# A change to a kernel

A Trainium2 kernel in raw Bass. Each change is traced through the code before it is run; then its result is given, and at the end why.

## The inputs

From the reference program:

~~~python
D_MODEL = 1024
BATCH = 1
SEQ = 512
DEPTH = 1
D_MIX = D_MODEL
D_REC = D_MIX // 2
D_ATT = D_MIX - D_REC
N_LRU_BLOCKS = 8
LRU_BLOCK = D_REC // N_LRU_BLOCKS
LRU_C = 8.0
CONV_WIDTH = 4
HEAD_DIM = 64
N_HEADS = D_ATT // HEAD_DIM
DILATED_PATTERNS = ((128, 1), (512, 4), (2048, 16))
ROPE_THETA = 10000.0
NORM_EPS = 1e-6
NEG_INF = -1e30
D_IN_PROJ = 2 * D_REC + 4 * D_ATT
SPLIT_IDX = (D_REC, 2 * D_REC, 2 * D_REC + D_ATT, 2 * D_REC + 2 * D_ATT, 2 * D_REC + 3 * D_ATT)
GRID_W = 64
CTX_LEN = 256
N_BRANCH = 3
BRANCH_WIDTH = D_MODEL // 2
POOL_WINDOWS = (2, 4, 8, 16)
POOL_GROUPS = len(POOL_WINDOWS)
POOL_GROUP_DIM = BRANCH_WIDTH // POOL_GROUPS
DIFF_HEAD_DIM = 64
DIFF_HEADS = BRANCH_WIDTH // (2 * DIFF_HEAD_DIM)
DIFF_V_DIM = 2 * DIFF_HEAD_DIM
DIFF_QK_WIDTH = DIFF_HEADS * 2 * DIFF_HEAD_DIM
DIFF_V_WIDTH = DIFF_HEADS * DIFF_V_DIM
ROPE_AXIS_FREQS = DIFF_HEAD_DIM // 4
Q_BLOCK = 128
RWKV_HEAD = 64
RWKV_HEADS = BRANCH_WIDTH // RWKV_HEAD
DECAY_LORA = 64
def setup_inputs(seed=0):
    out = dict(first_inputs(seed))
    for name, value in second_inputs(seed + 1).items():
        if name != "x":
            out[name + "_2"] = value
    return out
def setup_inputs(seed=0):
    import zlib
    import numpy as np
    out = dict(_drawn_inputs(seed))
    spreads = {}
    factors = {'conv_b': 3.531,
     'b_rg_a': 8.0,
     'b_rg_x': 8.0,
     'norm1_g_2': 4.24,
     'norm2_g_2': 3.234,
     'pool_scale_2': 3.405,
     'q_norm_g_2': 8.0,
     'k_norm_g_2': 8.0,
     'lambda_qk_2': 4.548,
     'subln_g_2': 27.596,
     'decay_w2_2': 6.55,
     'aaa_a0_2': 2.711,
     'aaa_a2_2': 3.628,
     'k_k_2': 22.417,
     'k_a_2': 3.399,
     'gn_w_2': 43.028,
     'gn_b_2': 64.0}
    for name, (base, spread) in spreads.items():
        noise = np.random.default_rng([zlib.crc32(name.encode()), seed]).standard_normal(out[name].shape)
        drawn = base * np.exp(spread * noise) if base else spread * noise
        out[name] = jnp.asarray(drawn.astype(out[name].dtype))
    for name, factor in factors.items():
        out[name] = (out[name] * factor).astype(out[name].dtype)
    return out
~~~

## The kernel

This version passes the check below. Parts that the changes do not touch are left out, as marked.

~~~python
import math
from contextlib import ExitStack
import numpy as np
import concourse.bass as bass
from concourse import mybir
F = mybir.dt.float32
I32 = mybir.dt.int32
U32 = mybir.dt.uint32
ALU = mybir.AluOpType
ACT = mybir.ActivationFunctionType
AX = mybir.AxisListType.X
D = 1024
S = 512
# ... lines 14 to 24 left out
COL_SPEC = [
    ("c", 8), ("c2", 8), ("cc", 8), ("conv_w", 16), ("conv_b", 4), ("b_a", 4), ("b_x", 4), ("lam", 4),
    ("norm_rec", 4), ("qn", 1), ("kn", 1), ("mu0", 15), ("mu1", 15), ("w0", 8), ("a0", 8), ("k_k", 4),
# ... lines 28 to 66 left out
class Line:
# ... lines 68 to 72 left out
    def wait_ge(self, *tokens):
        for sem, value in tokens:
            if value > self.seen.get(id(sem), 0):
                self.seen[id(sem)] = value
                self.e.wait_ge(sem, value)
    def then_inc(self, *name):
        if not self.chain:
            self.ins.then_inc(self.sem, 1)
            self.n += 1
        assert self.dry or self.at[name] == self.n, name
        assert not self.dry or name not in self.at, name
        self.at[name] = self.n
        return self
    def mark(self, *name):
        self.at[name] = self.n
    def last(self):
        return self.sem, self.n
# ... lines 90 to 105 left out
    def scatter(self, dst, idx, src, signal):
        self.e.indirect_dma_start(dst, bass.IndirectOffsetOnAxis(ap=idx, axis=0), src, None).then_inc(*signal)
    def tt(self, out, a, b, op):
        self.begins()
        return self.ends(self.e.tensor_tensor(out, a, b, op))
# ... lines 111 to 142 left out
    def act(self, out, a, func, **kw):
        self.begins()
        return self.ends(self.e.activation(out, a, func, **kw))
    def mm(self, out, lhs, rhs, start, stop):
        return self.ends(self.e.matmul(out, lhs, rhs, start=start, stop=stop))
    def tr(self, out, a, ident):
        return self.ends(self.e.transpose(out, a, ident))
class Psum:
# ... lines 151 to 155 left out
    def take(self, ring, *name):
        i = self.turn.get(ring, 0)
        self.turn[ring] = i + 1
        banks = ring[i % len(ring)]
        banks = banks if isinstance(banks, tuple) else (banks,)
        tokens = [t for b in banks if self.who[b] is not None for t in self.freed.get(self.who[b], ())]
        for b in banks:
            self.who[b] = name
        if len(banks) == 1:
            self.place[name] = self.tile[:, banks[0], :]
        else:
            self.place[name] = self.tile[:, banks[0]:banks[-1] + 1, :].rearrange("p a b -> p (a b)")
        return tokens
    def __getitem__(self, name):
        return self.place[name if isinstance(name, tuple) else (name,)]
    def free(self, token, *name):
        self.freed[name] = (token,)
# ... lines 173 to 214 left out
        self.before = {c: order[n - len(bufs)] for n, c in enumerate(order) if n >= len(bufs)}
# ... lines 216 to 223 left out
def build(nc, T_):
# ... lines 225 to 240 left out
    with ctx:
        A_ = ctx.enter_context(nc.sbuf_tensor("arena", [128, NCOL], F))
        PSUM = ctx.enter_context(nc.psum_tensor("psum", [128, 8, 512], F))
        def sem(n):
            return ctx.enter_context(nc.semaphore(n))
        T, V, A, G, Y = Line(sem("s_pe"), False), Line(sem("s_dve"), True), Line(sem("s_act"), True), \
            Line(sem("s_pool"), True), Line(sem("s_sp"), False)
        ps = Psum(PSUM)
# ... lines 249 to 283 left out
        VN, GB = [ar.get(2048, t=4, s=512) for _ in range(2)]
# ... lines 285 to 300 left out
        small = ar.get(64)
        mark2 = ar.top
        TB = ar.get(NROPE)
        RP = {n: TB[:, a:b] for n, (a, b) in ROPES.items()}
        PW, lqb, SUB = ar.get(512, g=4, d=128), ar.get(256), ar.get(512)
        mark3 = ar.top
        PP = ar.get(4 * 528, m=4, s=528)
        pt = [ar.get(528) for _ in range(2)]
        B0 = ar.get(2048, m=4, s=512)
        QD, KD, VD = ar.get(2048, m=4, s=512), ar.get(3072, m=4, s=768), ar.get(3072, t=6, s=512)
        tmd = [ar.get(512) for _ in range(4)]
        B1, st2 = ar.get(2048, m=4, s=512), ar.get(64)
        Pm2 = [ar.get(768) for _ in range(2)]
        over = Arena(A_, mark3 + 4 * 528 + 2 * 528 + 2048, mark3)
        Pm = [[over.get(768) for _ in range(2)] for _ in range(2)] + [Pm2]
        AT = [over.get(768) for _ in range(2)]
        ATN = [tmd[0], tmd[1]]
        ar.top = mark2
        R, K, VR = ar.get(2048, m=4, s=512), ar.get(3072, m=4, s=768), ar.get(3072, t=6, s=512)
        WL, AL, SG, KK = ar.get(768), ar.get(768), ar.get(512), ar.get(3072, m=4, s=768)
        YS = ar.get(2048, t=4, s=512)
        W2, A2, G2 = ar.get(512), ar.get(512), ar.get(512)
        mk_top = ar.top
        MK = ar.get(NMASK)
        IRK, COEF, STG, ka1 = ar.get(32, m=4, h=8), ar.get(32, t=4, h=8), ar.get(64), ar.get(4)
        MM = {n: MK[:, a:b] for n, (a, b) in MASKS.items()}
        mark4 = ar.top
        PR, vt, kt = [ar.get(772) for _ in range(2)], [ar.get(768) for _ in range(2)], [ar.get(768) for _ in range(2)]
        m01 = ar.get(16)
        ar.top = mark4
        GW, GBi, B2 = K[:, :, 0:128], K[:, :, 128:256], R
        def place(first, w, **dims):
            for r in (*first, ar):
                if r.top + w <= r.n:
                    return r.get(w, **dims)
            raise AssertionError("no room")
        own = [[Arena(A_, 12288, 4096), Arena(A_, mark0 + 8192, mark0 + 4096)],
               [Arena(A_, 4096, 0), Arena(A_, mark0 + 4096, mark0), Arena(A_, base + 2048, base)]]
        class Rec:
            def __init__(self, d):
                g_ = lambda w, **dims: place(own[d], w, **dims)
                self.GB, self.GK = [[g_(1024, h=8, n=128) for _ in range(2)] for _ in range(2)]
                self.AR = [g_(1024, m=4, j=2, s=128) for _ in range(2)]
                self.KB = g_(1024, j=2, m=4, s=128)
                self.KNB = [g_(1024, j=2, n=512) for _ in range(2)]
                self.TT = [g_(512, h=8, n=64) for _ in range(2)]
                self.TI, self.XB = [g_(512, h=8, n=64) for _ in range(2)]
                self.sig, self.ag, self.L = [g_(512, m=4, s=128) for _ in range(3)]
                self.e2, self.ex = self.sig, self.L
                self.Lr = g_(520, c=8, t=65)
                self.MP = [g_(256, m=4, v=64) for _ in range(4)]
                self.X0, self.SA = g_(512), g_(512)
                self.DD = [ar.get(8, m=4, c=2) for _ in range(3)]
# ... lines 354 to 361 stand in the diff
        assert b01_top >= mark4
        ar.top = b01_top
        B01, MG = ar.get(4096, b=2, m=4, s=512), ar.get(4096, m=8, s=512)
        gt = [MK[:, 512 * i:512 * (i + 1)] for i in range(4)]
        br = [B01[:, 0], B01[:, 1], B2]
        ar.top = mark2 + 10240
        GP, GM = [ar.get(32, t=4, e=8) for _ in range(2)]
        GI, TIx = [ar.get(32, U32, t=4, e=8) for _ in range(2)]
        TV = ar.get(32, t=4, e=8)
        RT = ar.get(4 * 36, t=4, e=36)
        EQ, LE, E1, E2, IN, RK, Q_, QP, DM = [ar.get(128, t=4, e=32) for _ in range(9)]
        EF, DF, Gg = [ar.get(8, t=4, e=2) for _ in range(3)]
        grp, sm_, pg, dif, exd, g1_, g2_ = [ar.get(4) for _ in range(7)]
        gex = ar.get(16, t=4, e=4)
        OVi, OVx, cnt, ov, o1, onesr = [ar.get(32) for _ in range(6)]
        EID, EB = ar.get(16), ar.get(32)
        SUM = ar.get(160, t=5, e=32)
        DI, TOK, IDX = ar.get(8, I32, t=4, e=2), ar.get(4, I32), ar.get(NB, I32)
        keep = ar.top
        assert keep == mark2 + 10240 + SMALL, keep - mark2 - 10240
        rowA, gs2, sh2, n2 = [ar.get(1024) for _ in range(4)]
        sq3 = n2
        WRT = ar.get(288, k=8, e=36)
        assert ar.top <= mk_top
        ar.top = mark2 + 2048
        ht3 = [ar.get(1024) for _ in range(4)]
        tt_ = [ar.get(512) for _ in range(2)]
        ar.top = mark2 + 8192
        YO = [ar.get(1024) for _ in range(2)]
        ar.top = keep
        rest = [ar.get(4096) for _ in range(2)]
        assert ar.top == b01_top
        ar.top += 4096
        rest += [ar.get(4096), HT.rearrange("p k s -> p (k s)")]
        ar.top = mark2
        XG = [ar.get(1024) for _ in range(2)]
        XT = [ar.get(1024, k=8, s=128) for _ in range(2)]
        SGm, AC = [ar.get(512) for _ in range(2)], [ar.get(512) for _ in range(2)]
        ACT_T = [ar.get(512, k=4, s=128) for _ in range(2)]
        rowC = ar.get(1024)
        assert ar.top <= mark2 + 8192
        j0 = len(MAIN_CHUNKS) % 3
        ebufs = [wbufs[j0], B01.rearrange("p b m s -> p (b m s)"), wbufs[(j0 + 1) % 3], wbufs[(j0 + 2) % 3], *rest]
        def used(n):
            return [c for p in range(n + 1) for c in [(p, q) for q in range(4 if p < n else 0)] + [(p - 1, q) for q in (4, 5) if p]]
        WE = Stream(ebufs, [dma(f"we{i}") for i in range(8)], used(NP))
        WO = Stream(ebufs[0:6], [dma(f"wo{i}") for i in range(6)], used(NO))
        y12 = [[ebufs[i // 2][:, 1024 * (2 * (i % 2) + j):1024 * (2 * (i % 2) + j + 1)] for j in range(2)] for i in range(4)]
        hl = lambda k: HT[:, k, :]
        hc = lambda k: HCT[:, k, :]
        wk = lambda c: W.buf(c).rearrange("p (k n) -> p k n", k=8)
        wq = lambda c: W.buf(c).rearrange("p (k n) -> p k n", k=4)
        c4 = lambda n: slice(128 * n, 128 * n + 128)
# ... lines 415 to 434 left out
        def turn8(name, n, h, ring):
            for half in range(2):
                T.wait_ge(*ps.take(ring, name, n, half))
# ... lines 438 to 441 left out
        def turn8_act(name, n, dst, i):
            A.wait_ge(T[name, n, 0])
            A.act(dst[:, 0:4, c4(i)], q4(ps[name, n, 0]), ACT.Copy).then_inc(name, n, 0)
            ps.free(A.last(), name, n, 0)
        def turn8_dve(name, n, dst, i):
            V.wait_ge(T[name, n, 1])
            V.cp(dst[:, 4:8, c4(i)], q4(ps[name, n, 1])).then_inc(name, n, 1)
# ... lines 449 to 470 left out
        def pre_scalar():
            def row(j):
# ... lines 473 to 475 left out
                A.act(mrow[j % 3], ps["mr", j], ACT.Copy).then_inc("mr", j)
# ... lines 477 to 552 left out
        def proj1_scalar():
# ... lines 554 to 556 left out
            for c, m in PROJ1:
# ... lines 558 to 561 left out
                if c == 6:
                    A.act(XA[:, m, 4:516], b, ACT.Copy).then_inc("xa", m)
                    ps.free(A.last(), "p1", c, m)
                elif c == 7:
                    A.act(GA[:, m, :], b, ACT.Sigmoid).then_inc("ga", m)
                elif c == 10:
                    A.act(VN[:, m, :], b, ACT.Copy).then_inc("v1", m)
                    ps.free(A.last(), "p1", c, m)
                else:
                    A.act(GB[:, m, :], b, ACT.Sigmoid).then_inc("gb", m)
        def proj1_vector():
# ... lines 573 to 602 left out
            for c, m in PROJ1:
# ... lines 604 to 607 left out
                if c in (7, 11):
                    g = (GA if c == 7 else GB)[:, m, :]
# ... lines 610 to 617 left out
        def ada_tensor(j, q, ring):
            c, M = ada_chunk(j), ada_m(j)
            if q < 2:
                if q == 0:
                    T.wait_ge(W.landed(c), *ps.take(ring, "ada", j))
# ... lines 623 to 626 left out
            T.wait_ge(d_bias["bias"], A["adp", j], *ps.take(ring, "ads", j))
# ... lines 628 to 631 left out
        def ada_scalar(j, q):
            if q == 1:
# ... lines 634 to 638 left out
                A.act(mrow[j % 3], ps["ada", j], ACT.Copy).then_inc("adp", j)
                ps.free(A.last(), "ada", j)
            if q == 2:
                A.wait_ge(T["ads", j])
                A.act(mrow[j % 3][0:ada_m(j), :], ps["ads", j][0:ada_m(j), :], ACT.Copy).then_inc("ada", j)
                ps.free(A.last(), "ads", j)
        def ada_gpsimd(j):
            dst = mods1[j * 512:(j + 1) * 512].unsqueeze(0) if j < 6 else mods2[:, (j - 6) * 512:(j - 5) * 512]
            G.wait_ge(A["ada", j])
            G.dma(dst, mrow[j % 3][0:ada_m(j), :], d_mod[j % 3].up("mod", j))
# ... lines 649 to 659 left out
        def lru_tensor():
# ... lines 661 to 667 left out
            T.wait_ge(*ps.take(LBANK, "rs"))
            for m in range(4):
                T.wait_ge(A["rsq", m])
                T.mm(ps["rs"], ones, tm[m % 2], m == 0, m == 3).then_inc("rs", m)
            return steps
        def lru_scalar():
# ... lines 674 to 676 left out
            for m in range(4):
# ... lines 678 to 684 left out
                A.wait_ge(V["ms", m])
                A.act(tm[3], tm[3], ACT.Sqrt).then_inc("ms", m)
# ... lines 687 to 689 left out
            for m in range(4):
                if m > 1:
                    A.wait_ge(T["rs", m - 2])
                A.act(tm[m % 2], XC[:, m, :], ACT.Square).then_inc("rsq", m)
            A.wait_ge(T["rs", 3])
            A.act(tm[2], ps["rs"], ACT.Sqrt, bias=eps[:, 0:1], scale=1.0 / 512).then_inc("rsr")
            ps.free(A.last(), "rs")
            return steps
        def lru_vector():
# ... lines 699 to 714 left out
            for m in range(4):
# ... lines 716 to 724 left out
                V.stt(tm[3], tm[3], 2.0, tm[4], ALU.mult, ALU.mult).then_inc("ms", m)
                V.tt(tm[1], tm[1], xc, ALU.mult)
                V.wait_ge(A["ms", m])
# ... lines 728 to 769 left out
        def att_scalar(steps):
            for x in range(len(IT1) + 3):
# ... lines 772 to 780 left out
                if 0 <= x - 2 < len(IT1):
# ... lines 782 to 785 left out
                    A.act(PTb[(x - 2) % 2][:, 0:n], ps["pt1", x - 2][:, 0:n], ACT.Copy).then_inc("pt1", x - 2)
# ... lines 787 to 795 left out
        def att_vector():
# ... lines 797 to 801 left out
            for x in range(len(IT1) + 3):
# ... lines 803 to 813 left out
                if 0 <= x - 3 < len(IT1) and IT1[x - 3][1] == 7:
# ... lines 815 to 824 left out
                    V.tt(y, y, GB[:, i, :], ALU.mult).then_inc("yg", i)
# ... lines 826 to 872 left out
        def out1_scalar():
# ... lines 874 to 877 left out
            for i in range(4):
# ... lines 879 to 883 left out
                A.act(msb[i % 2][:, 0:512], ps["mix", i, 0], ACT.Copy).then_inc("mix", i)
# ... lines 885 to 981 left out
        def proj2_scalar():
            def normed(n, m):
# ... lines 984 to 986 left out
                elif n != "q":
# ... lines 988 to 996 left out
            for n, m in TILES2:
                if n == "pool":
                    A.wait_ge(T["p2", n, m], V["pz"])
                    A.act(PP[:, m, 8:520], ps["p2", n, m], ACT.Copy).then_inc("pool", m)
# ... lines 1001 to 1005 left out
                elif n == "v":
                    A.wait_ge(T["p2", n, m])
                    A.act(VD[:, m, :], ps["p2", n, m], ACT.Copy).then_inc("v2", m)
# ... lines 1009 to 1014 left out
        def proj2_vector():
            def pooled(m):
# ... lines 1017 to 1021 left out
                while step < w:
                    dst = pt[j % 2]
                    n2_ = n - step
                    V.tt(dst[:, 0:n2_], src[:, 0:n2_], src[:, step:step + n2_], ALU.add)
                    src, n, step, j = dst, n2_, step * 2, j + 1
                o, dst = 8 - w // 2, pt[j % 2]
                V.wait_ge(d_tb["sub"])
                V.tt(dst[:, 0:512], src[:, o:o + 512], RP["cnt"][:, m * 512:(m + 1) * 512], ALU.mult)
                V.tt(dst[:, 0:512], dst[:, 0:512], u[:, 8:520], ALU.subtract).then_inc("pool", m)
# ... lines 1031 to 1034 left out
            def normed(n, m):
# ... lines 1036 to 1039 left out
                V.stt(raw, ps["p2", n, m][:, 0:w], P["qn" if n == "q" else "kn"], sq, ALU.mult, ALU.mult).then_inc("nrm", n, m)
# ... lines 1041 to 1074 left out
        def diff_tensor():
# ... lines 1076 to 1081 left out
            for x in range(NX + 3):
                if x < NX:
                    i, h = IT2[x]
                    for mp in range(2):
                        T.wait_ge(*ps.take(SPAIR, "s2", x, mp))
                        b, r = ps["s2", x, mp], slice(64 * mp, 64 * mp + 64)
                        T.mm(b[:, 0:512], QD[r, h, c4(i)], KD[r, h, 0:512], True, True)
                        T.mm(b[:, 512:768], QD[r, h, c4(i)], KD[r, h, 512:768], True, True).then_inc("s2", x, mp)
# ... lines 1090 to 1106 left out
        def diff_scalar():
            A.wait_ge(T["end2"], V["end2"], d_br["b0"])
            for x in range(NX + 3):
                if x < NX:
                    o = 4 * (x % 2)
                    for mp in range(2):
                        A.wait_ge(V["m2", x, mp])
                        if x > 2:
                            A.wait_ge(T["pt2", x - 3])
                        A.act(Pm[x % 3][mp], ps["s2", x, mp][:, 0:768], ACT.Exp, bias=st2[:, o + mp:o + mp + 1],
                              scale=0.125, accum_out=st2[:, 8 + o + mp:9 + o + mp]).then_inc("e2", x, mp)
                        ps.free(A.last(), "s2", x, mp)
                if 0 <= x - 2 < NX:
# ... lines 1120 to 1122 left out
                    A.act(AT[(x - 2) % 2], ps["pt2", x - 2][:, 0:768], ACT.Copy).then_inc("pt2", x - 2)
                    ps.free(A.last(), "pt2", x - 2)
                if 0 <= x - 3 < NX and IT2[x - 3][1] == 3:
# ... lines 1126 to 1132 left out
                    A.act(y, ps["o2", i], ACT.Copy)
# ... lines 1134 to 1138 left out
        def diff_vector():
# ... lines 1140 to 1143 left out
            for x in range(NX + 3):
                if x < NX:
                    o = 4 * (x % 2)
                    for mp in range(2):
                        s = st2[:, o + mp:o + mp + 1]
                        V.wait_ge(T["s2", x, mp])
                        if x > 1:
                            V.wait_ge(A["e2", x - 2, mp])
                        V.red(s, ps["s2", x, mp][:, 0:768], ALU.max)
                        V.ts(s, s, -0.125, None, ALU.mult).then_inc("m2", x, mp)
# ... lines 1154 to 1179 left out
        def proj3_gpsimd():
            G.wait_ge(*end3())
            for dst, n in ((W2, "decay_w2"), (A2, "aaa_a2"), (G2, "gate_w2"), (MK, "masks")):
                G.dma(dst, T_[n], d_rw.up(n))
# ... lines 1184 to 1220 left out
        def proj3_scalar():
            def values(fi):
                for hf in range(2):
                    n = 4 - 2 * hf
                    A.wait_ge(T["vt", fi, hf])
                    A.act(VR[:, 4 * hf:4 * hf + n, c4(fi - 8)], ps["vt", fi, hf][:, 0:n * 128].rearrange("p (q s) -> p q s", q=n),
                          ACT.Copy)
# ... lines 1228 to 1241 left out
            for c, m, fi in TILES3:
                if fi > 1:
                    A.wait_ge(V["sh", fi - 2])
                if has_c(fi):
                    A.wait_ge(T["p3c", fi])
                    A.act(PR[fi % 2][:, 1:257], ps["p3c", fi][:, 0:256], ACT.Copy)
# ... lines 1248 to 1250 left out
                A.act(PR[fi % 2][:, 258:770], ps["p3", fi], ACT.Copy).then_inc("p3", fi)
# ... lines 1252 to 1263 left out
        def proj3_vector():
# ... lines 1265 to 1281 left out
            for c, m, fi in TILES3:
# ... lines 1283 to 1286 left out
                elif fi < 8:
                    dl, dc = K[:, fi - 4, 256:768], K[:, fi - 4, 0:256]
                elif fi < 12:
                    dl, dc = v_[:, 256:768], v_[:, 0:256]
                elif fi < 14:
# ... lines 1292 to 1298 left out
                for dst, o, n in ((dl, 258, 512), (dc, 1, 256)):
                    if dst is not None:
                        V.ts(dst, pr[:, o:o + n], m01[:, fi:fi + 1], None, ALU.mult)
                        V.stt(dst, pr[:, o - 1:o - 1 + n], P["mu0"][:, fi:fi + 1], dst, ALU.mult, ALU.add)
                        V.stt(dst, pr[:, o + 1:o + 1 + n], P["mu1"][:, fi:fi + 1], dst, ALU.mult, ALU.add)
# ... lines 1304 to 1311 left out
        def rec_order():
            def slot(n):
                inv = ["g1", "g2", "kn", "ti", "x1", "u1", "x2", "u2", "x3", "u3", "x4", "u4", "x5", "u5"] if n < 6 else []
# ... lines 1315 to 1326 left out
            rows = []
            for d in range(2):
# ... lines 1329 to 1331 left out
                rows.append([(k, d, n, h) for k, n, h in row] + [("end", d, 0, 0)])
            out = rows[0][:WOVEN]
            for i in range(WOVEN, len(rows[0]) + WOVEN):
                out += rows[0][i:i + 1] + rows[1][i - WOVEN:i - WOVEN + 1]
# ... lines 1336 to 1338 left out
        rows = lambda i: slice(64 * i, 64 * i + 64)
        h8 = lambda a: a.rearrange("p (h n) -> p h n", h=8)
        m4 = lambda a: a.rearrange("p (m n) -> p m n", m=4)
# ... lines 1342 to 1344 left out
        def rec_sync():
# ... lines 1346 to 1348 left out
            for dst, n in ((GW, "gn_w_2"), (GBi, "gn_b_2")):
                Y.dma(dst, T_[n][0, :].partition_broadcast(128).rearrange("p (m s) -> p m s", m=4), d_gn.up(n))
        def finish_tensor(c, ring):
# ... lines 1352 to 1356 left out
            T.wait_ge(*ps.take(ring, "fg", c))
            T.mm(ps["fg", c], SG[:, c4(i)], G2, True, True).then_inc("fg", c)
            yield
            T.wait_ge(V["fy", c], *ps.take(ring, "ft", c))
            for q in range(4):
                T.tr(ps["ft", c][:, c4(q)], YS[:, i, c4(q)], ident)
            T.then_inc("ft", c)
            yield
        def finish_scalar(c, st):
# ... lines 1366 to 1373 left out
            A.act(B2[:, :, c4(c - 2)], q4(ps["ft", c]), ACT.Copy).then_inc("b2", c)
            ps.free(A.last(), "ft", c)
            yield
        def finish_vector(d, n, c, q_, st, y_done):
            i = c - 2
            y = YS[:, i, :]
# ... lines 1380 to 1395 left out
            V.tt(q3, VR[:, c, :].rearrange("p (h d) -> p h d", h=8), bc(COEF[:, i, :], 64), ALU.mult)
# ... lines 1397 to 1403 left out
        def rec_tensor(step, d, n, h_, fin):
            B, c = recs[d], recs[d].order[n]
            GB, GK, AR, KNB, TT, ring = B.GB[n % 2], B.GK[n % 2], B.AR[n % 2], B.KNB[n % 2], B.TT[n % 2], B.ring
            if step == "p1":
                for k, (wgt, lo) in enumerate(((W2, WL), (A2, AL))):
                    T.wait_ge(*ps.take(ring, "wa", d, n, k))
                    for m in range(4):
                        T.mm(ps["wa", d, n, k][:, c4(m)], wgt[rows(d), c4(m)], lo[rows(d), c4(c)], True, True)
                    T.then_inc("wa", d, n, k)
            elif step in ("g1", "g2"):
                nm, j = (("b", 1), ("k", 0))[step == "g2"]
                w = wide3(d, n)
                T.wait_ge(V["kb%d" % j, d, n], V["ar", d, n])
                for q in range(2):
                    T.wait_ge(*ps.take(ring, "g", d, n, nm, q))
                for m in range(4):
                    for p in range(2):
                        for q in range(2):
                            rhs = AR[rows(q), m, 0:w // 64, rows(p)]
                            T.mm(m4(ps["g", d, n, nm, q])[rows(p), m, 0:w], B.KB[rows(q), j, m, rows(p)], rhs, True, True)
                            if (m, p) == (3, 1):
                                T.then_inc("g", d, n, nm, q)
                if step == "g2" and lat(d, n):
                    T.wait_ge(V["e2", d, n], *ps.take(ring, "co", d, n))
                    for m in range(4):
                        T.mm(ps["co", d, n][:, 0:8], B.e2[:, m, :], IRK[:, m, :], m == 0, m == 3)
                    T.then_inc("co", d, n)
            elif step == "kn":
                for j in range(2):
                    T.wait_ge(*ps.take(ring, "kn", d, n, j))
                    for m in range(4):
                        T.tr(ps["kn", d, n, j][:, c4(m)], B.KB[:, j, m, :], ident)
                    T.then_inc("kn", d, n, j)
            elif step == "ti":
                T.wait_ge(V["tt0", d, n], *ps.take(ring, "ti", d, n))
                for h in range(8):
                    for p in range(2):
                        T.mm(h8(ps["ti", d, n])[rows(p), h, :], TT[rows(p), h, :], MM["id64"][rows(p), :], True, True)
                T.then_inc("ti", d, n)
            elif step[0] == "x":
                lv = int(step[1])
                T.wait_ge(A["ti", d, n] if lv == 1 else V["tu", d, n, lv - 1], *ps.take(ring, "lx", d, n, lv))
                for h in range(8):
                    for p in range(2):
                        T.mm(h8(ps["lx", d, n, lv])[rows(p), h, :], GB[rows(p), h, 0:64], B.TI[rows(p), h, :], True, True)
                T.then_inc("lx", d, n, lv)
            elif step[0] == "u":
                lv = int(step[1])
                T.wait_ge(V["xb", d, n, lv], *ps.take(ring, "lu", d, n, lv))
                b = h8(ps["lu", d, n, lv])
                for h in range(8):
                    hh = slice(h, h + 1)
                    for p in range(2):
                        T.mm(b[rows(p), h, 32:64], B.XB[rows(p), h, :], half(TT[rows(p), hh, :], lv)[:, 0, :, 1 - d, :], True, True)
                    if lv < 5:
                        for p in range(2):
                            T.mm(b[rows(p), h, 0:32], TT[rows(p), h, :], half(B.XB[rows(p), hh, :], lv)[:, 0, :, d, :], True, True)
# ... lines 1461 to 1523 stand in the diff
                    fin[d, n] = finish_tensor(c, ring)
            elif step == "f":
                next(fin[d, n], None)
            else:
                T.mark("rend", d)
        def rec_scalar(step, d, n, h_, fin):
            B, c = recs[d], recs[d].order[n]
            if step == "p1":
                for k, (dst, b0) in enumerate(((B.sig, "w0"), (B.ag, "a0"))):
                    A.wait_ge(T["wa", d, n, k])
                    if n:
                        A.wait_ge(V["kb1", d, n - 1], V["e2", d, n - 1])
                        if lat(d, n - 1):
                            A.wait_ge(T["co", d, n - 1])
                    for m in range(4):
                        A.act(dst[:, m, :], ps["wa", d, n, k][:, c4(m)], ACT.Sigmoid, bias=P[b0][:, 4 * d + m:4 * d + m + 1])
                    A.then_inc("wa", d, n, k)
                    ps.free(A.last(), "wa", d, n, k)
            elif step == "p2":
                A.wait_ge(V["ls", d, n])
                for m in range(4):
                    A.act(B.e2[:, m, :], B.ag[:, m, :], ACT.Identity, scale=P["k_a"][:, m:m + 1], bias=ka1[:, m:m + 1])
                A.then_inc("e2a", d, n)
                if n:
                    A.wait_ge(V["ar", d, n - 1], V["kb0", d, n - 1])
                    if n > 2:
                        A.wait_ge(V["mp", d, 2 * n - 4])
                L8, own_ = B.L.rearrange("p m (c t) -> p (m c) t", c=2), B.Lr[:, :, 1 - d:65 - d]
                A.act(own_, L8, ACT.Exp, scale=-KAPPA)
                A.act(B.ex, B.L, ACT.Exp, scale=KAPPA)
                A.act(B.DD[n % 3].rearrange("p m c -> p (m c)").unsqueeze(2), B.Lr[:, :, 64 * (1 - d):64 * (1 - d) + 1],
                      ACT.Copy).then_inc("e", d, n)
            elif step == "kn":
                for j in range(2):
                    A.wait_ge(T["kn", d, n, j])
                    if n > 1:
                        A.wait_ge(T["done", d, n - 2])
                    A.act(B.KNB[n % 2][:, j, :], ps["kn", d, n, j], ACT.Copy).then_inc("kn", d, n, j)
                    ps.free(A.last(), "kn", d, n, j)
            elif step == "ti":
                A.wait_ge(T["ti", d, n])
                if n:
# ... lines 1566 to 1592 stand in the diff
            elif step == "f":
                next(fin[d, n], None)
            elif step == "end":
                A.mark("rend", d)
        def rec_gpsimd():
            G.wait_ge(*end4())
            for d in range(2):
                for b in (*recs[d].GB, *recs[d].GK):
                    G.zero(b)
                G.zero(recs[d].Lr[:, :, 64 * d:64 * d + 1], value=1.0)
                G.zero(recs[d].MP[0]).then_inc("z", d)
                G.mark("rend", d)
        def rec_vector(step, d, n, h_, fin):
            B, c = recs[d], recs[d].order[n]
            GB, GK, AR, TT = B.GB[n % 2], B.GK[n % 2], B.AR[n % 2], B.TT[n % 2]
            lm = lambda dd, lv: bm(MM["lm%d" % dd][:, 64 * lv:64 * lv + 64], 8)
            flat = lambda a: a.rearrange("p m s -> p (m s)")
            if step == "p2":
                L, sig, back = flat(B.L), flat(B.sig), slice(None, None, (1, -1)[d])
                V.wait_ge(A["wa", d, n, 0])
                if n:
                    V.wait_ge(A["e", d, n - 1], V["kb0", d, n - 1])
                V.scan(L[:, back], MM["rs%d" % d][:, back], sig[:, back]).then_inc("ls", d, n)
                V.wait_ge(A["wa", d, n, 1], A["e2a", d, n])
                V.stt(B.ag, B.ag, -1.0, KK[:, :, c4(c)], ALU.mult, ALU.mult)
                V.tt(B.e2, B.e2, K[:, :, c4(c)], ALU.mult)
            elif step == "p3":
                V.wait_ge(A["e", d, n], G["z", d])
                if n:
                    V.wait_ge(T["kn", d, n - 1, 1], T["g", d, n - 1, "k", 1])
                    if n > 1:
                        V.wait_ge(T["done", d, n - 2])
                V.tt(B.KB[:, 1], B.ag, B.ex, ALU.mult).then_inc("kb1", d, n)
                ar_ = lambda j: AR[:, :, j, :].rearrange("p m (c t) -> p m c t", c=2)
                lr = lambda o: B.Lr[:, :, o:o + 64].rearrange("p (m c) t -> p m c t", c=2)
                of = lambda a: a.rearrange("p m (c t) -> p m c t", c=2)
                V.tt(ar_(0), of(KK[:, :, c4(c)]), lr(d), ALU.mult)
                if lat(d, n):
                    V.tt(ar_(1), of(R[:, :, c4(c - 2)]), lr(1 - d), ALU.mult)
                V.then_inc("ar", d, n)
                V.tt(B.KB[:, 0], B.e2, B.ex, ALU.mult).then_inc("kb0", d, n)
                if lat(d, n):
                    V.tt(B.e2, B.e2, R[:, :, c4(c - 2)], ALU.mult)
                V.mark("e2", d, n)
            elif step in ("g1", "g2"):
                nm, dst = (("b", GB), ("k", GK))[step == "g2"]
                w = wide3(d, n)
                if n > 1:
                    V.wait_ge(T["done", d, n - 2])
                for q in range(2):
                    V.wait_ge(T["g", d, n, nm, q])
                    V.pred(dst[:, q:8:2, 0:w], bm(MM["si%d" % d].bitcast(U32)[:, 0:w], 4), m4(ps["g", d, n, nm, q])[:, :, 0:w])
                    ps.free(V.last(), "g", d, n, nm, q)
                V.then_inc("g", d, n, nm)
                if step == "g1":
                    V.tt(TT, GB[:, :, 0:64], lm(1 - d, 0), ALU.mult)
                    V.tt(TT, TT, bm(MM["id64"], 8), ALU.add).then_inc("tt0", d, n)
                elif lat(d, n):
                    V.wait_ge(T["co", d, n])
                    if second(n):
                        V.tt(COEF[:, c - 2, :], COEF[:, c - 2, :], ps["co", d, n][:, 0:8], ALU.add)
                    else:
                        V.cp(COEF[:, c - 2, :], ps["co", d, n][:, 0:8])
                    ps.free(V.last(), "co", d, n)
            elif step[0] == "x":
                lv = int(step[1])
                V.wait_ge(T["lx", d, n, lv])
                if lv > 1 or n:
                    V.wait_ge(T["lu", d, n, lv - 1] if lv > 1 else T["lu", d, n - 1, 5])
                V.tt(B.XB, h8(ps["lx", d, n, lv]), lm(d, lv), ALU.mult).then_inc("xb", d, n, lv)
                ps.free(V.last(), "lx", d, n, lv)
            elif step[0] == "u":
                lv = int(step[1])
                b = h8(ps["lu", d, n, lv])
                V.wait_ge(T["lu", d, n, lv])
                if lv < 5:
                    o = half(B.TI, lv)[:, :, :, d, :]
                    V.tt(o, o, b[:, :, 0:32].rearrange("p h (b m) -> p h b m", m=1 << lv), ALU.add)
                o = half(TT, lv)[:, :, :, 1 - d, :]
                V.tt(o, o, b[:, :, 32:64].rearrange("p h (b m) -> p h b m", m=1 << lv), ALU.add).then_inc("tu", d, n, lv)
                ps.free(V.last(), "lu", d, n, lv)
            elif step == "a":
                if (n, h_) == (0, 0):
                    V.wait_ge(G["z", d])
                    V.zero(B.MP[0]).then_inc("mp", d, 0)
            elif step == "m":
                i = 2 * n + h_ + 1
                V.wait_ge(T["ms", d, n, h_])
# ... lines 1681 to 1696 stand in the diff
                next(fin[d, n], None)
            elif step == "end":
                V.mark("rend", d)
        rend = lambda d: (T["rend", d], V["rend", d], A["rend", d], G["rend", d])
        GJ = [(n, m) for n in range(3) for m in range(8)]
        def merge_sync():
            Y.wait_ge(*rend(0), d_xd["ht"])
            Y.dma(HT.rearrange("p k s -> p (k s)"), htd, d_hb.up("ht"))
            load(34)
            load(40)
            Y.wait_ge(*rend(1))
            for c in (35, 36, 41, 37, 38, 42, 39, 43, 44):
                load(c)
        def merge_gpsimd():
            G.wait_ge(*rend(0), *rend(1))
            G.dma(X.rearrange("p t d -> p (t d)"), xd, d_xb.up("x"))
            G.wait_ge(T["br0"], V["br0"], A["br0"])
            G.dma(rowA, mods2[0, 2048:3072].partition_broadcast(128), d_rt.up("rowA"))
            G.dma(gs2, mods2[0, 4096:5120].partition_broadcast(128), d_rt.up("gs"))
            G.dma(sh2, mods2[0, 3072:4096].partition_broadcast(128), d_rt.up("sh"))
            G.dma(n2, T_["norm2_g_2"].partition_broadcast(128), d_rt.up("n2"))
            G.dma(WRT, T_["w_router"].rearrange("(k p) e -> p k e", p=128), d_rt.up("wr"))
            G.dma(TOK, T_["tok"], d_rt.up("tok"))
        def merge_tensor(last):
            T.wait_ge(d_hb["ht"])
            for n, m in GJ:
                cg, cb = 34 + 2 * n + m // 4, 40 + n
                T.wait_ge(W.landed(cg), *ps.take(ALL8, "gt", n, m))
                for k in range(8):
                    T.mm(ps["gt", n, m], wk(cg)[:, k, c4(m % 4)], HT[:, k, :], k == 0, k == 7)
                T.then_inc("gt", n, m)
                for g in last:
                    next(g, None)
                if m % 4 == 3:
                    T.mark("w", cg)
                T.wait_ge(W.landed(cb), *ps.take(ALL8, "br", n, m))
                if m == 0:
                    T.wait_ge(*([d_re0["b0"], d_re1["b1"]] if n < 2 else [A["b2", c] for c in (2, 3, 4, 5)]))
                for k in range(4):
                    T.mm(ps["br", n, m], wq(cb)[:, k, c4(m)], br[n][:, k, :], k == 0, k == 3)
                T.then_inc("br", n, m)
                if m == 7:
                    T.mark("w", cb)
                if (n, m) == (0, 7):
                    T.mark("br0")
        def merge_scalar(last):
            A.wait_ge(*rend(0), *rend(1), d_br["b1"])
            A.dma(B01[:, 0].rearrange("p m s -> p (m s)"), brd[0], d_re0.up("b0"))
            A.dma(B01[:, 1].rearrange("p m s -> p (m s)"), brd[1], d_re1.up("b1"))
            for j, (n, m) in enumerate(GJ):
                for g in last:
                    next(g, None)
                A.wait_ge(T["gt", n, m])
# ... lines 1750 to 1932 left out
        def expert_enter_tensor(T, V, ps, p, j, W_):
            w = [W_.buf((p, 2 * j + s)).rearrange("p (k n) -> p k n", k=8) for s in range(2)]
            T.wait_ge(W_.landed((p, 2 * j)), W_.landed((p, 2 * j + 1)), V["xt", p, 1], *ps.take(ALL8, "en", p, j))
            for k in range(8):
                for s in range(2):
                    r = slice(64 * s, 64 * s + 64)
# ... lines 1939 to 1947 left out
        def expert_leave_tensor(T, A, ps, p, W_):
            w = [W_.buf((p, 4 + s)).rearrange("p (k n) -> p k n", k=4) for s in range(2)]
            T.wait_ge(W_.landed((p, 4)), W_.landed((p, 5)), A["act", p])
            for hf in range(2):
                T.wait_ge(*ps.take(ALL8, "dn", p, hf))
                for k in range(4):
                    for s in range(2):
                        r = slice(64 * s, 64 * s + 64)
# ... lines 1956 to 1993 left out
        def experts_scalar(T, V, A, ps, n, first, yo):
            for p in range(n + 1):
# ... lines 1996 to 2000 left out
                if p >= 1:
# ... lines 2002 to 2004 left out
                    A.act(ACT_T[(p - 1) % 2], q4(ps["eb", p - 1]), ACT.Copy).then_inc("act", p - 1)
# ... lines 2006 to 2008 left out
                    for hf in range(2):
                        A.wait_ge(T["dn", p - 1, hf])
                        A.act(YO[(p - 1) % 2][:, hf * 512:(hf + 1) * 512], ps["dn", p - 1, hf], ACT.Copy)
# ... lines 2012 to 2245 left out
def params(i):
    def col(v):
        return np.ascontiguousarray(v, np.float32).reshape(-1, 128).T
    p = {
        "c": col(i["c"]), "c2": col(i["c_2"]), "cc": col(i["c_ctx_2"]), "conv_w": col(i["conv_w"][0]),
        "conv_b": col(i["conv_b"]), "b_a": col(i["b_rg_a"]), "b_x": col(i["b_rg_x"]), "lam": col(i["lru_lambda"]),
        "norm_rec": col(i["norm_rec"]), "qn": col(np.tile(i["q_norm_g_2"][0], 2)), "kn": col(np.tile(i["k_norm_g_2"][0], 2)),
# ... lines 2253 to 2287 left out
def mask_constants():
# ... lines 2289 to 2291 left out
    for d in range(2):
# ... lines 2293 to 2299 left out
        before = (t < s) if d == 0 else (t > s)
        c["si%d" % d] = np.concatenate([before, before | (t == s)], 1)
        c["rs%d" % d] = np.broadcast_to(np.arange(512)[None] % 64 != (0, 63)[d], (128, 512))
    return np.concatenate([c[n] for n, _ in MASK_SPEC], 1).astype(np.float32)
def rope_constants():
    tok = np.arange(S)
    f = (10000.0 ** (-np.arange(16) / 16.0)).astype(np.float32)
    rows, cols = (tok // 64).astype(np.float32), (tok % 64).astype(np.float32)
    p = np.arange(128)
    pos = np.where(((p % 64) < 32)[:, None], rows[None], cols[None])
# ... lines 2310 to 2353 left out
~~~

## The check

Each version is built for the chip and then run in the instruction-level simulator with its race detector on. The run must end, and the outputs must be finite and agree with the reference within bounds. A version can fail by a data race, a semaphore race, a deadlock, NaN or inf, wrong values, a read of memory that it has not written, or a refusal by the build. The simulator fills memory that was never written with NaN and refuses most reads of bytes that still belong to an earlier tile.

## Change 1, to the kernel above

~~~diff
--- before.py
+++ after.py
@@ -354,8 +354,7 @@
                 self.stg = STG[:, 32 * d:32 * d + 32]
                 self.order = ([0, 1, 2, 3, 4, 5], [1, 0, 5, 4, 3, 2])[d]
                 self.halves = ((0, 1), (1, 0))[d]
-                self.pair, self.bank0, self.bank1 = ((4 * d, 4 * d + 1),), (4 * d,), (4 * d + 1,)
-                self.ring = (4 * d + 2, 4 * d + 3)
+                self.bank, self.ybank, self.ring = (4 * d,), (4 * d + 1,), (4 * d + 2, 4 * d + 3)
                 self.q = self.ex.rearrange("p m s -> p (m s)")
         recs = [Rec(d) for d in range(2)]
         b01_top = mark2 + 10240 + SMALL + 8192
@@ -1461,63 +1460,64 @@
                 T.then_inc("lu", d, n, lv)
             elif step == "a":
                 p = B.halves[h_]
-                T.wait_ge(V["g", d, n, "k"], *ps.take(B.pair, "x0", d, n, h_))
+                T.wait_ge(V["g", d, n, "k"], *ps.take(B.bank, "x0", d, n, h_))
                 b = ps["x0", d, n, h_]
-                for q in range(2):
-                    for m in range(4):
-                        h, o = 2 * m + q, 512 * q + 64 * m
-                        T.mm(b[rows(p), o:o + 64], GK[rows(p), h, 0:64], VR[rows(p), c, h * 64:(h + 1) * 64], m == 0, False)
+                for m in range(4):
+                    for q in range(2):
+                        h = 2 * m + q
+                        T.mm(b[rows(p ^ q), 64 * m:64 * m + 64], GK[rows(p), h, 0:64], VR[rows(p), c, h * 64:(h + 1) * 64],
+                             m == 0, False)
                 T.then_inc("gv", d, n, h_)
-                T.wait_ge(V["mp", d, 2 * n + h_])
-                for q in (p, 1 - p):
-                    if q != p:
-                        T.wait_ge(T["gv", d, n, h_])
-                    for m in range(4):
-                        o = 512 * q + 64 * m
-                        T.mm(b[rows(p), o:o + 64], AR[rows(q), m, 0, rows(p)], B.MP[(2 * n + h_) % 4][rows(q), m, :], False, m == 3)
+                T.wait_ge(T["gv", d, n, h_], V["mp", d, 2 * n + h_])
+                for m in range(4):
+                    for q in range(2):
+                        T.mm(b[rows(p ^ q), 64 * m:64 * m + 64], AR[rows(q), m, 0, rows(p)],
+                             B.MP[(2 * n + h_) % 4][rows(q), m, :], False, m == 3)
                 T.then_inc("x0", d, n, h_)
             elif step == "s":
                 p = B.halves[h_]
-                T.wait_ge(A["x0", d, n, h_], V["tu", d, n, 5], *ps.take(B.bank0, "sa", d, n, h_))
-                for h in range(8):
-                    hs = slice(h * 64, h * 64 + 64)
-                    T.mm(ps["sa", d, n, h_][rows(p), hs], TT[rows(p), h, :], B.X0[rows(p), hs], True, True)
+                T.wait_ge(A["x0", d, n, h_], V["tu", d, n, 5])
+                b = ps["x0", d, n, h_]
+                for m in range(4):
+                    for q in range(2):
+                        h = 2 * m + q
+                        T.mm(b[rows(p ^ q), 64 * m:64 * m + 64], TT[rows(p), h, :], B.X0[rows(p), h * 64:h * 64 + 64], True, True)
                 T.then_inc("sa", d, n, h_)
-                T.wait_ge(A["kn", d, n, 1], *ps.take(B.bank1, "ms", d, n, h_))
+                T.wait_ge(A["kn", d, n, 1])
                 for m in range(4):
                     for q in range(2):
                         o = 128 * m + 64 * q
-                        T.mm(ps["ms", d, n, h_][rows(q), 64 * m:64 * m + 64], KNB[rows(p), 0, o:o + 64], VR[rows(p), c, o:o + 64],
+                        T.mm(b[rows(q), 256 + 64 * m:320 + 64 * m], KNB[rows(p), 0, o:o + 64], VR[rows(p), c, o:o + 64],
                              m == 0, False)
             elif step == "m":
-                p = B.halves[h_]
+                p, b = B.halves[h_], ps["x0", d, n, h_]
                 T.wait_ge(A["sa", d, n, h_])
                 for m in range(4):
                     for q in range(2):
                         o = 128 * m + 64 * q
-                        T.mm(ps["ms", d, n, h_][rows(q), 64 * m:64 * m + 64], KNB[rows(p), 1, o:o + 64], B.SA[rows(p), o:o + 64],
+                        T.mm(b[rows(q), 256 + 64 * m:320 + 64 * m], KNB[rows(p), 1, o:o + 64], B.SA[rows(p), o:o + 64],
                              False, m == 3)
                 T.then_inc("ms", d, n, h_)
             elif step == "y":
                 if lat(d, n):
-                    T.wait_ge(*ps.take(B.pair, "y", d, n))
-                    b = ps["y", d, n]
+                    T.wait_ge(*ps.take(B.ybank, "y", d, n))
+                    b, kept = ps["y", d, n], [B.MP[(2 * n + B.halves[p]) % 4] for p in range(2)]
                     for m in range(4):
                         for p in range(2):
-                            for q in range(2):
-                                o = 512 * q + 64 * m
-                                T.mm(b[rows(p), o:o + 64], AR[rows(q), m, 1, rows(p)], B.MP[(2 * n + B.halves[p]) % 4][rows(q), m, :],
-                                     m == 0, False)
+                            T.mm(b[rows(p), 128 * m + 64 * p:128 * m + 64 * p + 64], AR[rows(p), m, 1, rows(p)],
+                                 kept[p][rows(p), m, :], m == 0, False)
+                        for q in range(2):
+                            h, hs = 2 * m + q, slice(128 * m + 64 * q, 128 * m + 64 * q + 64)
+                            for p in range(2):
+                                T.mm(b[rows(p), hs], GK[rows(p), h, 64:128], VR[rows(p), c, hs], False, False)
+                            for p in range(2):
+                                T.mm(b[rows(p), hs], GB[rows(p), h, 64:128], B.SA[rows(p), hs], False, p == q)
                     T.then_inc("rs", d, n)
-                    for crossed in range(2):
-                        if crossed:
-                            T.wait_ge(T["rs", d, n])
-                        for m in range(4):
-                            for q in range(2):
-                                p, h, o = q ^ crossed, 2 * m + q, 512 * q + 64 * m
-                                hs = slice(h * 64, h * 64 + 64)
-                                T.mm(b[rows(p), o:o + 64], GK[rows(p), h, 64:128], VR[rows(p), c, hs], False, False)
-                                T.mm(b[rows(p), o:o + 64], GB[rows(p), h, 64:128], B.SA[rows(p), hs], False, m == 3)
+                    T.wait_ge(T["rs", d, n])
+                    for m in range(4):
+                        for p in range(2):
+                            o = 128 * m + 64 * (1 - p)
+                            T.mm(b[rows(p), o:o + 64], AR[rows(1 - p), m, 1, rows(p)], kept[p][rows(1 - p), m, :], False, True)
                     T.then_inc("y", d, n)
                 T.mark("done", d, n)
                 if second(n):
@@ -1566,27 +1566,21 @@
                     A.wait_ge(T["lx", d, n - 1, 5])
                 A.act(B.TI, h8(ps["ti", d, n]), ACT.Copy).then_inc("ti", d, n)
                 ps.free(A.last(), "ti", d, n)
-            elif step == "a":
-                p = B.halves[h_]
-                A.wait_ge(T["x0", d, n, h_])
-                if 2 * n + h_:
+            elif step in ("a", "s"):
+                nm, dst = (("x0", B.X0), ("sa", B.SA))[step == "s"]
+                p, out = B.halves[h_], dst.rearrange("p (m q v) -> p q m v", q=2, v=64)
+                A.wait_ge(T[nm, d, n, h_])
+                if step == "a" and 2 * n + h_:
                     A.wait_ge(T["sa", d, n - 1 + h_, 1 - h_])
-                out = B.X0.rearrange("p (m q v) -> p q m v", q=2, v=64)
-                A.act(out[rows(p)], ps["x0", d, n, h_].rearrange("p (q m v) -> p q m v", q=2, v=64)[rows(p), :, 0:4, :],
-                      ACT.Copy).then_inc("x0", d, n, h_)
-                ps.free(A.last(), "x0", d, n, h_)
-            elif step == "s":
-                p = B.halves[h_]
-                A.wait_ge(T["sa", d, n, h_])
-                if n:
+                if step == "s" and n:
                     A.wait_ge(T["done", d, n - 1])
-                A.act(B.SA[rows(p), :], ps["sa", d, n, h_][rows(p), :], ACT.Copy).then_inc("sa", d, n, h_)
-                ps.free(A.last(), "sa", d, n, h_)
+                for q in range(2):
+                    A.act(out[rows(p), q], m4(ps["x0", d, n, h_][rows(p ^ q), 0:256]), ACT.Copy)
+                A.then_inc(nm, d, n, h_)
             elif step == "y":
                 if lat(d, n) and not second(n):
                     A.wait_ge(T["y", d, n])
-                    out = YS[:, c - 2, :].rearrange("p (m q v) -> p q m v", q=2, v=64)
-                    A.act(out, ps["y", d, n].rearrange("p (q m v) -> p q m v", q=2, v=64)[:, :, 0:4, :], ACT.Copy).then_inc("y", c)
+                    A.act(YS[:, c - 2, :], ps["y", d, n], ACT.Copy).then_inc("y", c)
                     ps.free(A.last(), "y", d, n)
                 if second(n):
                     fin[d, n] = finish_scalar(c, B.stg)
@@ -1681,16 +1675,15 @@
                 if i > 3:
                     V.wait_ge(T["done", d, i // 2 - 2])
                 if i < 12:
-                    V.tt(B.MP[i % 4], m4(ps["ms", d, n, h_][:, 0:256]), B.MP[(i - 1) % 4], ALU.add)
+                    V.tt(B.MP[i % 4], m4(ps["x0", d, n, h_][:, 256:512]), B.MP[(i - 1) % 4], ALU.add)
+                    ps.free(V.last(), "x0", d, n, h_)
                     V.tt(B.MP[i % 4], B.MP[i % 4], bc(B.DD[n % 3][:, :, B.halves[h_]], 64), ALU.mult).then_inc("mp", d, i)
-                    ps.free(V.last(), "ms", d, n, h_)
                 else:
-                    ps.free(T["ms", d, n, h_], "ms", d, n, h_)
+                    ps.free(T["ms", d, n, h_], "x0", d, n, h_)
             elif step == "y":
                 if second(n):
                     V.wait_ge(T["y", d, n], A["y", c])
-                    y = YS[:, c - 2, :].rearrange("p (m q v) -> p q m v", q=2, v=64)
-                    V.tt(y, y, ps["y", d, n].rearrange("p (q m v) -> p q m v", q=2, v=64)[:, :, 0:4, :], ALU.add)
+                    V.tt(YS[:, c - 2, :], YS[:, c - 2, :], ps["y", d, n], ALU.add)
                     ps.free(V.last(), "y", d, n)
                     fin[d, n] = finish_vector(d, n, c, B.q if n < 5 else KK[:, d, 0:512], B.stg, T["y", d, n])
             elif step == "f":
~~~

### Trace

**Step 1. The hunks in order.**
- Rec fields: `pair`, `bank0` and `bank1` become `bank` (4d) and `ybank` (4d+1). `ring` keeps 4d+2 and 4d+3.
- `rec_tensor` "a": `x0` now sits in one bank, columns 0:256. The value of q picks the output partitions `rows(p ^ q)` instead of a bank.
- `rec_tensor` "s": `sa` overwrites columns 0:256 of the `x0` bank, and the `ms` partial goes to columns 256:512 of it. Two `ps.take` calls go.
- `rec_tensor` "m": same target, columns 256:512.
- `rec_tensor` "y": one bank, 512 columns in head order, crossed AR products last.
- `rec_scalar` "a" and "s" merge: two copies each, from `rows(p ^ q)` to `rows(p)`. Both frees go.
- `rec_scalar` "y": a plain 512-column copy.
- `rec_vector` "m": reads `x0` columns 256:512 and frees `x0`. "y" becomes a plain add.

**Step 2. Step "a": flags and row tiles.** Take d=0, n=0, h_=0, p=0. For m=0, q=0 the matmul has start True and writes partitions 0:64, columns 0:64. For q=1 it has start True and writes partitions 64:128. Per the Trainium skill on PSUM, such a start clears bits over the whole bank in the written quadrants only, so these two do not disturb each other. With m=1..3 and start False, clear bits give an overwrite. The second pass lands on set bits and adds.

Do row tiles meet in one bank × quadrant? The first pass uses row tile p for both outputs. The second uses row tile q on `rows(p ^ q)`, so each quadrant has one row tile. The line `T.wait_ge(T["gv", d, n, h_], V["mp", d, 2 * n + h_])` separates the passes. The kept "ti" and "x" steps also write one bank from two row tiles in different quadrants. This step holds.

**Step 3. ScalarE copy of x0.** `out` is p, q, m, v, so `out[rows(p), q]` is [64, 4, 64]. `m4(ps["x0", d, n, h_][rows(p ^ q), 0:256])` is [64, 4, 64] as well. Head 2m+q was written at `rows(p ^ q)`, column 64m, so the values match. Input and output start at 0 or 64, and fp32 PSUM reads are legal for ScalarE. A is a chained line, so `A.then_inc(nm, d, n, h_)` records the count after both copies.

**Step 4. Step "s", first half.** T waits for `A["x0", d, n, h_]`, so both copies have left the bank before `sa` overwrites columns 0:256. Every `sa` matmul has start True and is complete by itself. Clearing bits removes no data. Row tile p writes both quadrant pairs. The values are sound.

**Step 5. Step "s", second half: may `ms` begin while ScalarE still reads `sa`?** The order on T is:
- eight `sa` matmuls into bank 4d, columns 0:256, then `T.then_inc("sa", d, n, h_)`
- `T.wait_ge(A["kn", d, n, 1])`
- eight `ms` matmuls into bank 4d, columns 256:512, on `rows(0)` and `rows(1)`

ScalarE waits for `T["sa", d, n, h_]`, then reads columns 0:256 of the same bank, first on `rows(p)` and then on `rows(1-p)`. The columns are disjoint, but bank and quadrants are the same.

What orders the two? The only wait between is on `A["kn", d, n, 1]`. For h_=1 that token was already waited for at h_=0 of the same n. `Line.wait_ge` compares `value > self.seen`, so nothing is even emitted, and T runs straight from `sa` into `ms`. `V["tu", d, n, 5]` and `A["x0"]` both precede `sa`. For h_=0 the slot order is left out, but h_=1 does not need it.

T's wait for `A["sa"]` stands only in step "m", after these eight writes. Before the change `sa` was in bank 4d and `ms` in bank 4d+1, so the same freedom was harmless.

The Trainium skill on PSUM states that a TensorE write and a ScalarE read in one bank × quadrant at once raise a collision even at disjoint columns, and that guards must go by bank × quadrant. With real numbers for d=0, n=0, h_=1, p=1: ScalarE reads bank 0, partitions 64:128 and then 0:64, while TensorE writes bank 0, partitions 0:64 and 64:128 alternately. The copy starts at the very semaphore after which the writes are issued. Nothing orders these accesses, and this recurs for both directions in every chunk that runs these steps.

**Step 6. Step "m" and the bits for `ms`.** The m=0 matmul of `ms` has start True per quadrant pair, after the `sa` starts, and columns 320:512 then find clear bits. Step "m" waits for `A["sa", d, n, h_]` and adds onto set bits. Row tile p throughout. VectorE waits for `T["ms", d, n, h_]`, reads 256:512 and frees `x0`. ScalarE's read is covered transitively through `A["sa"]` before "ms". For i=12 the free token is `T["ms", d, n, h_]`, which also follows `A["sa"]`. The next `take(B.bank, "x0", ...)` therefore cannot come too early, and no wait runs in a circle.

**Step 7. Step "y".** Bank 4d+1 is used by nothing else of this direction. For m=0 the AR matmul starts `rows(p)` at columns 64p, one start per quadrant pair. By the bits alone, the GK product for hs = 128m+64q then either adds (p equal to q) or overwrites clear bits, and GB adds. Row tile p always goes to `rows(p)`. After `T["rs", d, n]` row tile 1-p writes `rows(p)` at columns 128m+64(1-p), where GK and GB set bits. Each head gets its AR, GK and GB terms once. The output is in head order, so the plain copy and the plain add into `YS` agree with it. `kept[p]` uses the same index as the removed expression. No reader touches this bank before `T["y", d, n]`.

**Step 8. Weighing.** Layouts, shapes and frees hold up. A fault is in step 5: ScalarE's copy of `sa` and TensorE's `ms` writes share bank 4d and its quadrants with no ordering. It exists on every schedule and needs no rare timing. The forecast is a PSUM bank conflict, reported as a race. The remaining doubt is whether the detector counts disjoint columns of a bank as a conflict.

Verdict before the run: it fails with a data race (chance of passing: 11 in 100).

### Result

The version failed with a data race.

~~~text
PsumBankConflict: PSUM bank conflict (core 0): Activation READ(psum) and the earlier PE WRITE(psum) both use PSUM bank 0, partitions 0-31, and nothing orders them: the earlier instruction is PE instruction #1927 and engine Activation is only synchronized with PE instructions through #1920.
Prior Instruction I-2302 :  PE Matmult out=[dt.float32@psum_set+448:[[4096, 64], [1, 64]]] in=[dt.float32@arena_set+29427:[[53100, 64], [1, 64]], dt.float32@arena_set+11648:[[53100, 64], [1, 64]]] start_tensor_calc=False stop_tensor_calc=False tile_size=(64, 64) tile_position=(0, 0) 
Current Instruction I-13637 : ACT Activation wait:S[s_act]>=399 out=[dt.float32@arena_set+46079:[[53100, 64], [128, 4], [1, 64]]] in=[dt.float32@psum_set:[[4096, 64], [1, 256]], 0, 1, 0] func=ActivationFunctionType.Copy  update:S[s_act]++1
~~~

## Why change 1 failed

Another version passed the same check. Against the failing version:

~~~diff
--- before.py
+++ after.py
@@ -1483,20 +1483,15 @@
                         h = 2 * m + q
                         T.mm(b[rows(p ^ q), 64 * m:64 * m + 64], TT[rows(p), h, :], B.X0[rows(p), h * 64:h * 64 + 64], True, True)
                 T.then_inc("sa", d, n, h_)
-                T.wait_ge(A["kn", d, n, 1])
-                for m in range(4):
-                    for q in range(2):
-                        o = 128 * m + 64 * q
-                        T.mm(b[rows(q), 256 + 64 * m:320 + 64 * m], KNB[rows(p), 0, o:o + 64], VR[rows(p), c, o:o + 64],
-                             m == 0, False)
             elif step == "m":
                 p, b = B.halves[h_], ps["x0", d, n, h_]
-                T.wait_ge(A["sa", d, n, h_])
-                for m in range(4):
-                    for q in range(2):
-                        o = 128 * m + 64 * q
-                        T.mm(b[rows(q), 256 + 64 * m:320 + 64 * m], KNB[rows(p), 1, o:o + 64], B.SA[rows(p), o:o + 64],
-                             False, m == 3)
+                T.wait_ge(A["kn", d, n, 1], A["sa", d, n, h_])
+                for j in range(2):
+                    for m in range(4):
+                        for q in range(2):
+                            o = 128 * m + 64 * q
+                            T.mm(b[rows(q), 256 + 64 * m:320 + 64 * m], KNB[rows(p), j, o:o + 64],
+                                 (VR[:, c, :], B.SA)[j][rows(p), o:o + 64], j == 0 and m == 0, j == 1 and m == 3)
                 T.then_inc("ms", d, n, h_)
             elif step == "y":
                 if lat(d, n):
@@ -1511,13 +1506,13 @@
                             for p in range(2):
                                 T.mm(b[rows(p), hs], GK[rows(p), h, 64:128], VR[rows(p), c, hs], False, False)
                             for p in range(2):
-                                T.mm(b[rows(p), hs], GB[rows(p), h, 64:128], B.SA[rows(p), hs], False, p == q)
+                                T.mm(b[rows(p), hs], GB[rows(p), h, 64:128], B.SA[rows(p), hs], False, False)
                     T.then_inc("rs", d, n)
                     T.wait_ge(T["rs", d, n])
                     for m in range(4):
                         for p in range(2):
                             o = 128 * m + 64 * (1 - p)
-                            T.mm(b[rows(p), o:o + 64], AR[rows(1 - p), m, 1, rows(p)], kept[p][rows(1 - p), m, :], False, True)
+                            T.mm(b[rows(p), o:o + 64], AR[rows(1 - p), m, 1, rows(p)], kept[p][rows(1 - p), m, :], False, m == 3)
                     T.then_inc("y", d, n)
                 T.mark("done", d, n)
                 if second(n):
~~~

The change puts `sa` and `ms` in one bank, `self.bank` (4d). In step "s" TensorE writes eight `sa` matmuls to columns 0:256 and signals. It then waits only on `A["kn", d, n, 1]` and writes eight `ms` matmuls to columns 256:512. ScalarE starts its copy at `T["sa", d, n, h_]`. The wait `A["sa", d, n, h_]` comes only in step "m".

The message fits this. `psum_set+448` is 256 + 64·3, so m=3. The output's 64 partitions are reported from 0, and with `tile_position=(0, 0)` this gives p=0 and q=0. Bank 0 gives d=0, and with p=0 that gives h_=0. Both flags are False, as for `m == 0, False` at m=3. It is the seventh `ms` matmul, and #1920 plus seven is #1927, so #1920 is likely the last `sa` matmul. The read of columns 0:256 is likely the q=0 half of the `sa` copy. Which chunk n is not printed.

The repair moves the KNB·VR matmuls into step "m", behind `T.wait_ge(A["kn", d, n, 1], A["sa", d, n, h_])`. That orders every `ms` write after the copy, a cure. Its other changed lines alter only stop flags in step "y", in a bank that the message does not name. The old kernel was protected by separate banks, `bank0` and `bank1`.

The deciding rule is from the Trainium skill on PSUM: two engines on one bank × quadrant at once collide, disjoint columns included. A chip would be harmed: if the accesses overlap, it raises an error and reads mostly return wrong data.

The trace in hindsight. The forecast was right. Step 5 decided it: `ms` writes follow `sa` with no wait on `A["sa"]`, while ScalarE reads the same bank and quadrants. Its worked case was h_=1; the reported pair is h_=0, a case it left aside because the slot order was not printed. The result shows that there, too, the wait on `A["kn", d, n, 1]` did not order the read. Step 6's remark that "no wait runs in a circle" leans on the partly left-out order in `rec_order`; the later version passed with the same free points. The doubt in step 8, whether disjoint columns count, is settled: columns 0:256 against 448:512 were refused.

To carry over. When two PSUM results that had separate banks are merged into one, check that each TensorE write into the merged bank is ordered, before or after, against every other engine's read of that bank in the same quadrants, even at disjoint columns.
